# A change to a kernel

A Trainium2 kernel in raw Bass. Each change is traced through the code before it is run; then its result is given, and at the end why.

## The inputs

From the reference program:

~~~python
D_MODEL = 1024
BATCH = 1
SEQ = 128
DEPTH = 1
DEC_BATCH = 1
DEC_SEQ = 1024
PAST_LEN = 256
GRID_W = 64
MIX_WIDTH = D_MODEL
HG_WIDTH = MIX_WIDTH // 2
HG_HEAD_DIM = 128
HG_HEADS = HG_WIDTH // HG_HEAD_DIM
ATT_WIDTH = MIX_WIDTH - HG_WIDTH
HEAD_DIM = 64
N_HEADS = ATT_WIDTH // HEAD_DIM
N_KV_HEADS = 2
KV_WIDTH = N_KV_HEADS * HEAD_DIM
IN_WIDTH = 5 * HG_WIDTH + ATT_WIDTH + 2 * KV_WIDTH
D_FF = 128 * ((8 * D_MODEL // 3 + 127) // 128)
CHUNK = 16
Q_BLOCK = 128
ROPE_THETA = 10000.0
N_MOD = 9
ALPHA = (2.0 * DEPTH) ** 0.25
BETA = (8.0 * DEPTH) ** -0.25
LN_EPS = 1e-6
RMS_EPS = 1e-6
f32 = jnp.float32
kernel_name = "hymba_hgrn2_gqa_macaron_deepnorm_prefix_dit_step"
_drawn_inputs = setup_inputs
def setup_inputs(seed: int = 0) -> dict:
    key = jax.random.key(seed)
    ks = jax.random.split(key, 24)
    nrm = lambda k, shape, scale: scale * jax.random.normal(k, shape, f32)
    d = D_MODEL
    col_scale = jnp.ones((IN_WIDTH,), f32)
    col_scale = col_scale.at[HG_WIDTH:2 * HG_WIDTH].set(BETA).at[IN_WIDTH - KV_WIDTH:].set(BETA)
    return {
        "x_prompt": nrm(ks[0], (BATCH, SEQ, d), 1.0),
        "x_sample": nrm(ks[1], (DEC_BATCH, DEC_SEQ, d), 1.0),
        "cache_k": nrm(ks[2], (DEC_BATCH, DEPTH, PAST_LEN, N_KV_HEADS, HEAD_DIM), 1.0),
        "cache_v": nrm(ks[3], (DEC_BATCH, DEPTH, PAST_LEN, N_KV_HEADS, HEAD_DIM), 0.5),
        "state_hgrn_fwd": nrm(ks[4], (DEC_BATCH, DEPTH, HG_HEADS, HG_HEAD_DIM, HG_HEAD_DIM), 0.5),
        "state_hgrn_bwd": nrm(ks[5], (DEC_BATCH, DEPTH, HG_HEADS, HG_HEAD_DIM, HG_HEAD_DIM), 0.5),
        "c": nrm(ks[6], (DEC_BATCH, d), 1.0),
        "c_ctx": nrm(ks[7], (d,), 1.0),
        "w_mod": nrm(ks[8], (DEPTH, d, N_MOD * d), 0.5 * d ** -0.5),
        "b_mod": nrm(ks[9], (DEPTH, N_MOD * d), 0.02),
        "w_ffn1_in": nrm(ks[10], (DEPTH, d, 2 * D_FF), BETA * d ** -0.5),
        "w_ffn1_out": nrm(ks[11], (DEPTH, D_FF, d), BETA * D_FF ** -0.5),
        "w_ffn2_in": nrm(ks[12], (DEPTH, d, 2 * D_FF), BETA * d ** -0.5),
        "w_ffn2_out": nrm(ks[13], (DEPTH, D_FF, d), BETA * D_FF ** -0.5),
        "w_in": nrm(ks[14], (DEPTH, d, IN_WIDTH), d ** -0.5) * col_scale,
        "w_out": nrm(ks[15], (DEPTH, MIX_WIDTH, d), BETA * MIX_WIDTH ** -0.5),
        "q_norm_g": 1.0 + nrm(ks[16], (DEPTH, HEAD_DIM), 0.05),
        "k_norm_g": 1.0 + nrm(ks[17], (DEPTH, HEAD_DIM), 0.05),
        "hg_norm_g": 1.0 + nrm(ks[18], (DEPTH, HG_WIDTH), 0.05),
        "lb_logits_fwd": nrm(ks[19], (DEPTH + 1, HG_WIDTH), 0.5),
        "lb_logits_bwd": nrm(ks[20], (DEPTH + 1, HG_WIDTH), 0.5),
        "ln_g": 1.0 + nrm(ks[21], (DEPTH, 3, d), 0.05),
        "ln_b": nrm(ks[22], (DEPTH, 3, d), 0.02),
    }
def setup_inputs(seed=0):
    import zlib
    import numpy as np
    out = dict(_drawn_inputs(seed))
    spreads = {}
    factors = {'cache_k': 8.0,
     'cache_v': 8.0,
     'state_hgrn_fwd': 8.0,
     'state_hgrn_bwd': 8.0,
     'w_ffn1_in': 3.286,
     'w_ffn1_out': 3.288,
     'w_ffn2_in': 3.384,
     'w_ffn2_out': 3.376,
     'q_norm_g': 8.0,
     'hg_norm_g': 8.0}
    for name, (base, spread) in spreads.items():
        noise = np.random.default_rng([zlib.crc32(name.encode()), seed]).standard_normal(out[name].shape)
        drawn = base * np.exp(spread * noise) if base else spread * noise
        out[name] = __import__('jax').numpy.asarray(drawn.astype(out[name].dtype))
    for name, factor in factors.items():
        out[name] = (out[name] * factor).astype(out[name].dtype)
    return out
~~~

## The kernel

This version passes the check below. Parts that the changes do not touch are left out, as marked.

~~~python
from contextlib import ExitStack
import numpy as np
import concourse.bass as bass
from concourse import mybir
ALU = mybir.AluOpType
ACT = mybir.ActivationFunctionType
F32 = mybir.dt.float32
F16 = mybir.dt.float16
F32R = mybir.dt.float32r
I32 = mybir.dt.int32
AX_X = mybir.AxisListType.X
P = 128
# ... lines 13 to 16 left out
NT = TOK // P
CTX_T = N_LAT // P
# ... lines 19 to 26 left out
HGH = 4
NH, NKV, DH = 8, 2, 64
QW, KVW = NH * DH, NKV * DH
# ... lines 30 to 42 left out
PASSES = ((0, 0), (0, 1), (1, 0))
# ... lines 44 to 55 left out
        self.eng, self.sem, self.n = eng, sem, 0
# ... lines 57 to 61 left out
    def begin(self, i, per, before=0):
# ... lines 63 to 76 left out
    return nc.vector.tensor_reduce(out, x, AX_X, ALU.max, apply_absolute_value=True)
class Feed:
    def __init__(self, K, ctx, nc, tag, src, tmp, banks, scale_i, shift_i):
        self.K, self.nc, self.src, self.tmp, self.banks = K, nc, src, tmp, banks
        self.scale_i, self.shift_i = scale_i, shift_i
        sem = lambda n: K.semaphore(f"{tag}_{n}")
        self.turned, self.affine, self.hi, self.lo = sem("turned"), sem("affine"), sem("feed_hi"), sem("feed_lo")
# ... lines 84 to 92 left out
    def turn(self, pe, wait_chunk):
        for c in range(NCH):
            wait_chunk(c)
            for k in range(KT):
                self.turn_piece(pe, c, k)
    def scale(self, act, chunks=range(NCH)):
        K, nc, nb = self.K, self.nc, len(self.banks)
# ... lines 100 to 114 left out
        K, nc = self.K, self.nc
# ... lines 116 to 122 left out
        self.K, self.nc, self.ln_i, self.gate_i = K, nc, ln_i, gate_i
        self.res_src, self.out_dst, self.gB, self.bB, self.xo = res_src, out_dst, gB, bB, xo
        sem = lambda n: K.semaphore(f"{tag}_{n}")
# ... lines 126 to 131 left out
        self.gates, self.rows = sem("gate_rows_loaded"), sem("ln_rows_loaded")
# ... lines 133 to 136 left out
        K = self.K
# ... lines 138 to 175 left out
    def unit(self, dve, t, Y):
        dve.wait_ge(self.bn, t + 1)
        dve.wait_ge(self.rstd, t + 1)
        nc = self.nc
        nc.vector.tensor_scalar(Y[:, t, :], Y[:, t, :], self.mv[:, t, 0:1], self.rs[:, t:t + 1],
                                ALU.subtract, ALU.mult).then_inc(self.z, 1)
        if t == 0:
            dve.wait_ge(self.rows, 32)
        else:
            dve.wait_ge(self.stored, 16 * t)
        dve.wait_ge(self.z, t + 1)
        self.link(nc.vector.tensor_tensor(self.xo, Y[:, t, :], self.gB, ALU.mult))
        nc.vector.tensor_tensor(self.xo, self.xo, self.bB, ALU.add).then_inc(self.xo_done, 1)
# ... lines 189 to 204 left out
        self.K, self.nc = K, nc
        sem = lambda n: K.semaphore(f"mod_{n}")
# ... lines 207 to 230 left out
        K, rows1, rows2 = self.K, self.rows1, self.rows2
        turned = lambda a: a.rearrange("(j p) -> j p", p=P)
# ... lines 233 to 269 left out
        nc, K = self.nc, self.K
# ... lines 271 to 281 left out
        nc, K = self.nc, self.K
# ... lines 283 to 323 left out
        K = self.K
# ... lines 325 to 337 left out
        nc, K = self.nc, self.K
# ... lines 339 to 342 left out
        for i, c0 in enumerate((C_LBF, C_LBB)):
# ... lines 344 to 348 left out
        nc, K, link, bounds = self.nc, self.K, self.link, self.bounds
# ... lines 350 to 361 left out
    def step(self, dve, n):
        nc = self.nc
        g, s = n // self.STEPS, n % self.STEPS
        k, v = s // 2, s % 2
        load = 4 * g + k // 2
        w = self.ring[load % 4][:, k % 2, :]
        acc, factor = self.acc[:, v, :], self.silu[:, k, v:v + 1]
        if v == 0 and k % 2 == 0:
            dve.wait_ge(self.w_in[load % 4], 16 * (load // 4 + 3))
        if s == 0:
            if g:
                dve.wait_ge(self.summed, g)
            if self.ORDER[g] in self.ROWS:
                dve.wait_ge(self.base_in, 16 * (self.ROWS.index(self.ORDER[g]) + 1))
        if s >= 2:
            dve.wait_ge(self.stepped, n - 1)
            ins = nc.vector.scalar_tensor_tensor(acc, w, factor, acc, ALU.mult, ALU.add)
        elif self.ORDER[g] in self.ROWS:
            ins = nc.vector.scalar_tensor_tensor(acc, w, factor, self.base[:], ALU.mult, ALU.add)
        else:
            ins = nc.vector.tensor_scalar(acc, w, factor, None, ALU.mult)
        ins.then_inc(self.stepped, 1)
    def late_columns(self, dve):
        nc, K, M, link, bounds, ncol = self.nc, self.K, self.K.mod, self.link, self.bounds, self.ncol
# ... lines 386 to 411 left out
        nc, K, link, bounds = self.nc, self.K, self.link, self.bounds
# ... lines 413 to 419 left out
def ffn_phase(nc, K, place, banks, tag, w_in, w_out, res_src, out_dst, gate_i, ln_i, feed_i, unit_i, first=False):
    with ExitStack() as ctx:
        sem = lambda n: K.semaphore(f"{tag}_{n}")
# ... lines 423 to 446 left out
        pa, pu, py = banks[0:2], banks[2:4], banks[4:7]
# ... lines 448 to 457 left out
        block = ctx.enter_context(nc.Block())
# ... lines 459 to 715 left out
        def _(dve):
# ... lines 717 to 776 left out
            def add(i, t, fresh=False):
                for half in range(2):
# ... lines 779 to 783 left out
                    else:
                        ins = nc.vector.scalar_tensor_tensor(dst, py[m % 3], hq[:], dst, ALU.mult, ALU.add)
# ... lines 786 to 900 left out
        def _(gp):
            if mod:
                mod.constants(gp)
            norm.pool(gp)
def qkv_phase(nc, K, place, banks):
    NH10 = NH + NKV
    with ExitStack() as ctx:
        sem = lambda n: K.semaphore(f"qkv_{n}")
# ... lines 909 to 922 left out
        hi, lo, acc, left = sem("w_hi"), sem("w_lo"), sem("accumulated"), sem("left_psum")
# ... lines 924 to 927 left out
        block = ctx.enter_context(nc.Block())
        @block.sync
        def _(sp):
            def load(m):
                col = pieces[m]
                sp.dma_start(wraw[m % 2][:], wv[:, :, col:col + W]).then_inc(raw_in[m % 2], 16)
            load(0)
            load(1)
            sp.dma_start(g[:, 0, :], K.q_g.broadcast_to([P, DH])).then_inc(consts, 16)
            sp.dma_start(g[:, 1, :], K.k_g.broadcast_to([P, DH])).then_inc(consts, 16)
            for i in range(2):
                sp.dma_start(tab[:, i], K.rope[i].rearrange("(t p) d -> p t d", p=P)).then_inc(consts, 16)
            sp.wait_ge(lo, 1)
            load(2)
            sp.wait_ge(left, 3 * NT)
            sp.dma_start(K.new_v, K.V[:, CTX_T, :]).then_inc(cached, 16)
            sp.wait_ge(roped, NT)
            sp.dma_start(K.new_k, K.QK[:, CTX_T, QW:]).then_inc(cached, 16)
            sp.wait_ge(cached, 32)
        @block.tensor
        def _(pe):
# ... lines 949 to 953 left out
            for m in range(NP):
                pe.wait_ge(lo, m + 1)
# ... lines 956 to 970 left out
        def _(act):
            for m in range(len(pieces)):
# ... lines 973 to 975 left out
                nc.scalar.activation(w[m % 2][0][:], wraw[m % 2][:], ACT.Copy, scale=ws[:, m:m + 1]).then_inc(hi, 1)
                if m >= 1:
                    for t in range(NT):
                        u = (m - 1) * NT + t
                        act.wait_ge(acc, u + 1)
                        nc.scalar.activation(K.QK[:, t, (m - 1) * W:m * W], banks[u % 4][:, 0:W], ACT.Copy,
                                             scale=winv[:, m - 1:m]).then_inc(left, 1)
            m = NP - 1
            for t in range(NT + 1):
                if t < NT:
# ... lines 986 to 988 left out
                    nc.scalar.activation(K.V[:, t, :], banks[u % 4][:, KVW:W], ACT.Copy, scale=winv[:, m:m + 1]).then_inc(left, 1)
# ... lines 990 to 992 left out
                    nc.scalar.activation(sq[t % 2][:], K.QK[:, t, :], ACT.Square).then_inc(squared, 1)
        @block.gpsimd
        def _(gp):
            link = Chain(gp, pchain)
            link(nc.gpsimd.memset(half[:], -0.5))
            for t in range(NT):
                gp.wait_ge(summed, t + 1)
                link(nc.gpsimd.tensor_scalar(ss[:, t, :], ss[:, t, :], 1.0 / DH, EPS, ALU.mult, ALU.add))
                nc.gpsimd.tensor_tensor(ss[:, t, :], ss[:, t, :], half[:], ALU.pow).then_inc(rstd, 1)
        @block.vector
        def _(dve):
# ... lines 1004 to 1009 left out
            for m in range(NP):
                dve.wait_ge(w_spread, m + 1)
                link(nc.vector.tensor_reduce(wmax[:, m:m + 1], p_spread[m][:, 0:P], AX_X, ALU.max))
                power_of_two(nc, link, wmax[:, m:m + 1], wq[:, m:m + 1], ws[:, m:m + 1])
                nc.vector.tensor_tensor(winv[:, m:m + 1], wq[:, m:m + 1], K.unit_a[:, 1:2], ALU.mult).then_inc(w_scale, 1)
                dve.wait_ge(hi, m + 1)
                nc.vector.scalar_tensor_tensor(w[m % 2][1][:], wraw[m % 2][:], ws[:, m:m + 1], w[m % 2][0][:],
                                               ALU.mult, ALU.subtract).then_inc(lo, 1)
# ... lines 1018 to 1020 left out
            def normed(t):
                dve.wait_ge(rstd, t + 1)
                x = K.QK[:, t, :].rearrange("p (h d) -> p h d", d=DH)
                link(nc.vector.tensor_tensor(x, x, ss[:, t, :].unsqueeze(2).broadcast_to([P, NH10, DH]), ALU.mult))
                for i, a, b in ((0, 0, NH), (1, NH, NH10)):
                    ins = nc.vector.tensor_tensor(x[:, a:b, :], x[:, a:b, :], g[:, i, :].unsqueeze(1).broadcast_to([P, b - a, DH]), ALU.mult)
                    link(ins)
                cos = tab[:, 0, t, :].unsqueeze(1).broadcast_to([P, NH10, DH])
                A, B = ra[:].rearrange("p (h d) -> p h d", d=DH), rb[:].rearrange("p (h c s e) -> p h c s e", h=NH10, c=2, s=2)
                link(nc.vector.tensor_tensor(A, x, cos, ALU.mult))
                x5 = K.QK[:, t, :].rearrange("p (h c s e) -> p h c s e", h=NH10, c=2, s=2)
                sin = tab[:, 1, t, :].rearrange("p (c s e) -> p c s e", c=2, s=2)
                for s in range(2):
                    link(nc.vector.tensor_tensor(B[:, :, :, s, :], x5[:, :, :, 1 - s, :],
                                                 sin[:, :, s, :].unsqueeze(1).broadcast_to([P, NH10, 2, DH // 4]), ALU.mult))
                nc.vector.tensor_tensor(K.QK[:, t, :], ra[:], rb[:], ALU.add).then_inc(roped, 1)
                dve.wait_ge(roped, t + 1)
            for t in range(NT + 1):
                if t < NT:
                    dve.wait_ge(squared, t + 1)
                    nc.vector.tensor_reduce(ss[:, t, :], sq[t % 2][:].rearrange("p (h d) -> p h d", d=DH), AX_X, ALU.add).then_inc(summed, 1)
                if t >= 1:
                    normed(t - 1)
def attention_phase(nc, K, place, banks):
    HPK = NH // NKV
    with ExitStack() as ctx:
        sem = lambda n: K.semaphore(f"att_{n}")
# ... lines 1048 to 1270 stand in the diff
    with ExitStack() as ctx:
        sem = lambda n: K.semaphore(f"scan_{n}")
        raw = place("scan_w_raw", [P, 5, KT, P])
        W = [[place(f"scan_w_{s}_{x}", [P, KT, P], F16) for x in ("hi", "lo")] for s in range(2)]
        rmax, wmax, wq, ws, winv = (place(f"scan_w_{n}", [P, 5]) for n in ("row_max", "max", "unit", "scale", "inverse"))
        spread = place("scan_w_max_spread", [P, 5 * P])
        q, acc = place("scan_q", [P, TOK]), place("scan_out", [P, TOK])
        v, v_next = place("scan_v", [P, NT, P]), place("scan_v_next", [P, NT, P])
        B = [[place(f"scan_buf_{d}_{i}", [P, TOK]) for i in range(4)] for d in range(2)]
        kb = place("ke_blocks", [P, 4, 4, P])
        S = place("states", [P, NSC, P])
        am = [place(f"weights_{i}", [P, 4 * P]) for i in range(2)]
        reset = place("scan_reset", [P, CH])
        mask = [place(f"mask_{d}", [P, P]) for d in range(2)]
        ones = place("ones", [P, P])
        zero = place("zero_state", [P, P])
        init = [place(f"init_state_{d}", [P, P]) for d in range(2)]
        fin = [place(f"final_state_{d}", [P, P]) for d in range(2)]
        sc = [place(f"chunk_sums_{d}", [P, 3, NSC]) for d in range(2)]
        lb = place("lower_bounds", [P, 3, 2, HGH])
        cur = place("head_cols", [P, 7])
# ... lines 1292 to 1304 left out
        COLS = [HGW, 4 * HGW, 0, 2 * HGW, 3 * HGW]
        FIRST = [0, NT, NT + NCH, NT + 2 * NCH, NT + 3 * NCH]
        NBLK, NU = len(COLS), NT + 4 * NCH
# ... lines 1308 to 1327 left out
        block = ctx.enter_context(nc.Block())
        @block.sync
        def _(sp):
            def initial(h):
                for d, src in enumerate((K.state_f, K.state_b)):
                    sp.dma_start(init[d][:], src[bass.ds(h, 1)].rearrange("o k v -> (o k) v")).then_inc(init_in, 16)
            def final(h):
                for d, dst in enumerate((K.new_f, K.new_b)):
                    sp.dma_start(dst[bass.ds(h, 1)].rearrange("o k v -> (o k) v"), fin[d][:]).then_inc(stored, 16)
            def load(h, b):
                sp.dma_start(raw[:, b], wv[:, :, COLS[b] + h * P:COLS[b] + (h + 1) * P]).then_inc(raw_in, 16)
            def spread_max(h):
# ... lines 1340 to 1342 left out
                sp.dma_start(spread[:], K.spread[0:5, :].rearrange("j p -> (j p)").unsqueeze(0).broadcast_to([P, NBLK * P])).then_inc(w_spread, 16)
# ... lines 1344 to 1365 left out
        def _(gp):
            link = Chain(gp, pchain)
            link(nc.gpsimd.memset(kb[:], 0.0))
            link(nc.gpsimd.memset(zero[:], 0.0))
            link(nc.gpsimd.memset(ones[:], 1.0))
            link(nc.gpsimd.memset(reset[:], 1.0))
            link(nc.gpsimd.memset(view_chunks(reset)[:, :, 0:1], 0.0))
            for d in range(2):
                m3 = view_chunks(mask[d])
                link(nc.gpsimd.memset(mask[d][:], 1.0))
                link(nc.gpsimd.affine_select(out=m3, in_=m3, compare_op=ALU.is_ge, fill=0.0, base=0,
                                             pattern=[[-SCAN, CPT], [0, SCAN]], channel_multiplier=1))
                link(nc.gpsimd.affine_select(out=m3, in_=m3, compare_op=ALU.is_ge, fill=0.0, base=SCAN - 1,
                                             pattern=[[SCAN, CPT], [0, SCAN]], channel_multiplier=-1))
                s = (1, -1)[d]
                link(nc.gpsimd.affine_select(out=mask[d][:], in_=mask[d][:], compare_op=ALU.is_ge, fill=0.0, base=0,
                                             pattern=[[s, P]], channel_multiplier=-s))
            gp.sem_inc(ready, 1)
        @block.tensor
        def _(pe):
# ... lines 1386 to 1403 left out
            def turn(h, d, r):
                R = h * RPH + 3 * d + r
                if r == 0:
                    pe.wait_ge(factors, h * 2 + d + 1)
                pe.wait_ge(kb_s, R + 1)
                for j, t in enumerate(rounds[d][r]):
                    last = nc.tensor.transpose(tr[:, j * P:(j + 1) * P], B[d][0][:, t * P:(t + 1) * P], K.ident[:])
                last.then_inc(kt_s, 1)
            def scan_round(h, d, r, nxt):
                _, Bq, Bi, Bd = B[d]
                tiles = rounds[d][r]
# ... lines 1415 to 1475 left out
        def _(act):
# ... lines 1477 to 1483 left out
            def evacuate(h, outputs):
                for u in outputs:
# ... lines 1486 to 1488 left out
                    if b == V_:
                        if i == 0:
                            act.wait_ge(v_ok, h + 1)
                        ins = nc.scalar.activation(v_next[:, i, :], proj[u % 3][:, 0:P], ACT.Copy, scale=winv[:, b:b + 1])
                    else:
# ... lines 1494 to 1496 left out
                        ins = nc.scalar.activation(dst, proj[u % 3][:, 0:CH], ACT.Sigmoid if b >= F0 else ACT.Silu,
                                                   scale=winv[:, b:b + 1])
# ... lines 1499 to 1516 left out
            def blocks(h, d, r):
                tiles = rounds[d][r]
# ... lines 1519 to 1521 left out
                for c in range(CPT):
                    rows = slice(c * SCAN, (c + 1) * SCAN)
# ... lines 1524 to 1735 left out
def mix_out_phase(nc, K, place, banks):
    with ExitStack() as ctx:
        sem = lambda n: K.semaphore(f"mixout_{n}")
        Y = K.Y
# ... lines 1740 to 1747 left out
        py = K.wide[2:4]
# ... lines 1749 to 1753 left out
        block = ctx.enter_context(nc.Block())
        @block.sync
        def _(sp):
            sp.dma_start(raw[:], wv).then_inc(raw_in, 16)
            norm.load(sp, lambda: None)
        @block.tensor
        def _(pe):
            pe.wait_ge(o_max, 1)
            spread_max(nc, K, banks[0][:, 0:P], otop[:]).then_inc(o_spread, 1)
            for t in range(NT):
                if t >= 2:
                    pe.wait_ge(y_taken, t - 1)
                n = 0
                for k in range(KT):
                    if t == 0:
                        pe.wait_ge(w_lo, k + 1)
                        pe.wait_ge(o_lo, k + 1)
                    for a, w in PASSES:
                        for half in range(2):
                            last = nc.tensor.matmul(py[t % 2][:, half * 512:(half + 1) * 512],
                                                    K.A[a][:, k, t * P:(t + 1) * P], wo[w][:, k, half * 512:(half + 1) * 512],
                                                    start=(n == 0), stop=(n == 3 * KT - 1))
                        n += 1
                last.then_inc(y_ready, 1)
            feed.turn(pe, lambda c: pe.wait_ge(norm.z, TPC * (c + 1)))
        @block.scalar
        def _(act):
            act.wait_ge(w_scale, 1)
            for k in range(KT):
                nc.scalar.activation(wo[0][:, k, :], raw[:, k, :], ACT.Copy, scale=ws[:, k:k + 1]).then_inc(w_hi, 1)
            act.wait_ge(o_scale, 1)
            for k in range(KT):
                nc.scalar.activation(K.A[0][:, k, :], K.O[:, k, :], ACT.Copy, scale=ofac[:, k:k + 1]).then_inc(o_hi, 1)
            feed.scale(act)
# ... lines 1788 to 1826 left out
        def _(gp):
            norm.pool(gp)
# ... lines 1829 to 1833 left out
    col = (n % GRID_W).astype(np.float32)[:, None] * inv
# ... lines 1835 to 1847 left out
    K.nc, K.held = nc, []
    place = Plan(nc, (nc.sbuf_base + 63) // 64 * 64)
    K.ident = place("ident", [P, P])
    K.mod = place("mod_cols", [P, 72, 2])
    K.cols = place("param_cols", [P, C_END])
    K.lbd = place("lb_logit_difference", [P, 2, HGH])
    K.unit_a = place("act_units", [P, 3])
    K.A = [place("act_hi", [P, KT, TOK], F16), place("act_lo", [P, KT, TOK], F16)]
    K.o_at = place.at
    K.Y = place("Y", [P, NT, D])
    phase = place.at
    mix = Plan(nc, K.o_at)
    K.O = mix("mix_out_T", [P, KT, TOK])
    mix_at = mix.at
    K.QK = mix("qk_rows", [P, NT, QW + KVW])
    K.V = mix("v_rows", [P, NT, KVW])
    att_at = mix.at
    K.scan_links = 91
    with ExitStack() as ctx:
        psum = ctx.enter_context(nc.psum_tensor("psum", [P, 4096], F32))
        K.score_banks = psum[:, 0:2560]
        K.wide = [psum[:, 1024 * i:1024 * (i + 1)] for i in range(4)]
        banks = [psum[:, 512 * i:512 * (i + 1)] for i in range(8)]
        K.mod_rows = nc.dram_tensor("mod_rows", (2, N_MOD * D), F32).ap()
        K.spread = nc.dram_tensor("partition_maxima", (8, P), F32).ap()
        x1 = nc.dram_tensor("x_after_1", (TOK, D), F32).ap()
        x2 = nc.dram_tensor("x_after_2", (TOK, D), F32).ap()
        K.x_rows = lambda t: K.x_sample[0, t * P:(t + 1) * P, :] if t < CTX_T else K.x_prompt[0]
        K.x1_rows = lambda t: x1[t * P:(t + 1) * P, :]
        K.x2_rows = lambda t: x2[t * P:(t + 1) * P, :]
# ... lines 1878 to 1898 left out
    K, arrays = Kernel(), {}
    def declare(attr, array):
        arrays["in_" + attr] = np.ascontiguousarray(array)
        K.__dict__[attr] = nc.dram_tensor("in_" + attr, arrays["in_" + attr].shape, F32, kind="ExternalInput").ap()
# ... lines 1903 to 1906 left out
        K.__dict__[name] = nc.dram_tensor("out_" + name, shape, F32, kind="ExternalOutput").ap()
    K.ln_g, K.ln_b = K.ln_g[0], K.ln_b[0]
    K.cache_k, K.cache_v = K.cache_k[0, 0], K.cache_v[0, 0]
    K.state_f, K.state_b = K.state_f[0, 0], K.state_b[0, 0]
    K.new_f, K.new_b = K.new_f[0, 0], K.new_b[0, 0]
    K.new_k = K.new_k[0, 0].rearrange("t h d -> t (h d)")
    K.new_v = K.new_v[0, 0].rearrange("t h d -> t (h d)")
# ... lines 1914 to 1916 left out
~~~

## The check

Each version is built for the chip and then run in the instruction-level simulator with its race detector on. The run must end, and the outputs must be finite and agree with the reference within bounds. A version can fail by a data race, a semaphore race, a deadlock, NaN or inf, wrong values, a read of memory that it has not written, or a refusal by the build. The simulator fills memory that was never written with NaN and refuses most reads of bytes that still belong to an earlier tile. The race detector takes semaphore waits and drains, with what follows from them, as order. Queue order serves between TensorE's matmuls and transposes, except in the row-tile case below; on another engine it does not order a compute instruction's write after an earlier compute instruction's read, whatever the distance. It also counts as data races, when nothing orders them, two engines on one PSUM bank and 32-partition quadrant, reads included; two matmuls from different row tiles of one tiling mode into one bank and quadrant; and two Pool instructions in which different Q7 cores both read or both write the same 16 partitions, the cores being counted from each operand's start partition. A wait on an engine's compute instruction covers its earlier compute instructions. Most reads of SBUF or PSUM bytes last written under another tensor's name are refused, padding included.

## Change 1, to the kernel above

~~~diff
--- before.py
+++ after.py
@@ -1048,223 +1048,335 @@
         NKT = 2 + NT
         LATK = 2 + CTX_T
         SC = DH ** -0.5
-        kT = [place(f"kT_{x}", [P, NKT * P], F32R) for x in ("hi", "lo")]
+        NPT = 4
+        NU = NT * NKV
+        ks = [place(f"k_stack_{kv}", [P, NKT * P], F32R) for kv in range(NKV)]
         vs = place("v_hi_lo", [P, NKT, NKV, 2, DH], F32R)
-        qs = place("q_stage", [P, HPK, NKV, DH])
-        qT = [place(f"qT_{x}", [P, HPK * P], F32R) for x in ("hi", "lo")]
+        qT = [[place(f"qT_{i}_{x}", [P, HPK * P], F32R) for x in ("hi", "lo")] for i in range(2)]
         spare = Plan(nc, K.o_at)
         pr = [[(spare if i == 0 and s < 3 else place)(f"probs_{i}_{s}", [P, LATK * P]) for s in range(HPK)] for i in range(2)]
         assert spare.at <= K.o_at + 4 * HGH * TOK
-        pt = [[place(f"probsT_{i}_{x}", [P, HPK * P], F32R) for x in ("hi", "lo")] for i in range(2)]
+        pt = [[place(f"probsT_{i}_{x}", [P, HPK * P], F32R) for x in ("hi", "lo")] for i in range(NPT)]
         ck, cv = place("cache_k_rows", [P, 2, KVW]), place("cache_v_rows", [P, 2, KVW])
-        nm = place("neg_max", [P, 2, HPK])
-        rsum = place("prob_sums", [P, 2, HPK])
-        rinv = place("prob_sum_inverse", [P, HPK])
-        rrow = place("inverse_rows", [DH, HPK * P])
+        low = place("score_min", [P, 2, HPK])
+        rsum, rinv = place("prob_sums", [P, 2, HPK]), place("prob_sum_inverse", [P, 2, HPK])
+        dg = [place(f"inverse_diagonal_{i}", [P, HPK, P]) for i in range(2)]
         lowh = place("pv_low_half", [DH, HPK * P])
-        osum = place("pv_sum", [DH, HPK * P])
         S5 = K.score_banks
         T = [banks[5], banks[6]]
         OB = banks[7]
-        cache_in, k_t, k_hi, k_lo, v_hi, v_lo = (sem(n) for n in ("cache_in", "k_turned", "k_hi", "k_lo", "v_hi", "v_lo"))
-        q_st, q_t, q_hi, q_lo = (sem(n) for n in ("q_staged", "q_turned", "q_hi", "q_lo"))
-        qk, mx, nmx, ex, rc = (sem(n) for n in ("scores", "max", "neg_max", "exp", "inverse"))
-        p_t, p_hi, p_lo, pv = (sem(n) for n in ("probs_turned", "probs_hi", "probs_lo", "pv"))
-        r_m, r_c, o_low, o_sum, o_out = (sem(n) for n in ("rows_made", "rows_copied", "low_copied", "o_summed", "o_out"))
+        cache_in, v_hi, v_lo, turned, hi, lo = (sem(n) for n in ("cache_in", "v_hi", "v_lo", "turned", "hi", "lo"))
+        s_main, s_tail, s_min, ex, inverse, diagonal = (
+            sem(n) for n in ("scores", "score_tails", "score_min", "exp", "inverse", "diagonal"))
+        pv, low_out, added = sem("pv"), sem("low_copied"), sem("o_added")
         block = ctx.enter_context(nc.Block())
-        ktile = lambda n: (ck[:, n, :] if n < 2 else K.QK[:, n - 2, QW:])
-        kbatches = [list(range(a, min(a + 4, NKT))) for a in range(0, NKT, 4)]
-        NU = CTX_T * NKV
-        def unit(t, kv):
-            if isinstance(t, int) and t == CTX_T:
-                return dict(t=t, kv=kv, u=NU + kv, kt=[NKT - 1], b0=NU * LATK + kv)
-            u = t * NKV + kv
-            return dict(t=t, kv=kv, u=u, kt=list(range(LATK)), b0=u * LATK)
-        def cuts(prev):
-            n = len(prev["kt"]) if prev else 0
-            edges = [-(-n * s // HPK) for s in range(HPK + 1)]
-            return [range(edges[s], edges[s + 1]) for s in range(HPK)]
-        def run(eng, step):
-            step(unit(0, 0), None, None)
-            step(unit(0, 1), unit(0, 0), None)
-            step(unit(1, 0), unit(0, 1), unit(0, 0))
-            with eng.Fori(1, CTX_T - 1, 1) as t:
-                step(unit(t, 1), unit(t, 0), unit(t - 1, 1))
-                step(unit(t + 1, 0), unit(t, 1), unit(t, 0))
-            L = CTX_T - 1
-            step(unit(L, 1), unit(L, 0), unit(L - 1, 1))
-            step(unit(CTX_T, 0), unit(L, 1), unit(L, 0))
-            step(unit(CTX_T, 1), unit(CTX_T, 0), unit(L, 1))
-            step(None, unit(CTX_T, 1), unit(CTX_T, 0))
-            step(None, None, unit(CTX_T, 1))
-        def score_pieces(cur, s):
-            if len(cur["kt"]) == 1:
-                return [((NKT - 1) * P, P, 1536 * (s % 2))]
-            if s % 2 == 0:
-                return [(0, 512, 0), (512, 512, 512), (1024, 256, 1024)]
-            return [(256, 512, 1536), (768, 512, 2048), (0, 256, 1280)]
-        def score_view(cur, s):
-            if len(cur["kt"]) == 1:
+        krows = lambda kt, kv: (ck[:, kt, kv * DH:(kv + 1) * DH] if kt < 2 else K.QK[:, kt - 2, QW + kv * DH:QW + (kv + 1) * DH])
+        twice = lambda rows: rows.unsqueeze(1).broadcast_to([P, 2, DH])
+        KB = [(0, 4), (4, 8), (8, NKT)]
+        def keys(u):
+            return range(LATK) if u < NKV * CTX_T else range(NKT - 1, NKT)
+        def full(u):
+            return u < NKV * CTX_T
+        tiles = [len(keys(u)) for u in range(NU)]
+        first = [sum(tiles[:u]) for u in range(NU + 1)]
+        turn_at, query_at, key_at = {}, {}, {}
+        n_turns = 0
+        for b in range(3):
+            key_at[0, b] = n_turns
+            n_turns += 1
+        query_at[0] = n_turns
+        n_turns += 1
+        for b in range(3):
+            key_at[1, b] = n_turns
+            n_turns += 1
+        query_at[1] = n_turns
+        n_turns += 1
+        for u in range(NU):
+            for n in range(LATK):
+                if n == 8 and u + 2 < NU:
+                    query_at[u + 2] = n_turns
+                    n_turns += 1
+                if n < tiles[u]:
+                    turn_at[u, n] = n_turns
+                    n_turns += 1
+        def score_view(u, s):
+            if not full(u):
                 return S5[:, 1536 * (s % 2):1536 * (s % 2) + P]
             return S5[:, 1280 * (s % 2):1280 * (s % 2) + LATK * P]
-        def needs_queries(cur):
-            return cur is not None and cur["kv"] == 0
         @block.sync
         def _(sp):
             sp.dma_start(ck[:], K.cache_k.rearrange("(t p) h d -> p t (h d)", p=P)).then_inc(cache_in, 16)
             sp.dma_start(cv[:], K.cache_v.rearrange("(t p) h d -> p t (h d)", p=P)).then_inc(cache_in, 16)
         @block.tensor
         def _(pe):
+            def bank_of(i):
+                if i >= 2:
+                    pe.wait_ge(lo, i - 1)
+                return T[i % 2]
+            def turn_keys(kv, b):
+                bank = bank_of(key_at[kv, b])
+                for j, kt in enumerate(range(*KB[b])):
+                    last = nc.tensor.matmul(bank[:, j * P:(j + 1) * P], twice(krows(kt, kv)), K.ident[:], start=True, stop=True)
+                last.then_inc(turned, 1)
+            def turn_queries(u):
+                if u >= NU:
+                    return
+                t, kv = u // NKV, u % NKV
+                bank = bank_of(query_at[u])
+                for j in range(HPK):
+                    h = kv * HPK + j
+                    last = nc.tensor.matmul(bank[:, j * P:(j + 1) * P], twice(K.QK[:, t, h * DH:(h + 1) * DH]), K.ident[:],
+                                            start=True, stop=True)
+                last.then_inc(turned, 1)
+            def scores(u, s, col, key, width):
+                for x in range(2):
+                    last = nc.tensor.matmul(S5[:, col:col + width], qT[u % 2][x][:, s * P:(s + 1) * P],
+                                            ks[u % NKV][:, key:key + width], start=(x == 0), stop=(x == 1))
+                return last
+            def main(u, s):
+                if not 0 <= u < NU:
+                    return
+                h = u * HPK + s
+                pe.wait_ge(lo, query_at[u] + 1)
+                if h >= 2:
+                    pe.wait_ge(ex, h - 1)
+                if not full(u):
+                    scores(u, s, 1536 * (s % 2), (NKT - 1) * P, P).then_inc(s_main, 1)
+                elif s % 2 == 0:
+                    scores(u, s, 0, 0, 512)
+                    scores(u, s, 512, 512, 512).then_inc(s_main, 1)
+                else:
+                    scores(u, s, 1536, 256, 512)
+                    scores(u, s, 2048, 768, 512).then_inc(s_main, 1)
+            def tails(u, pair):
+                if not 0 <= u < NU or not full(u):
+                    return
+                h = u * HPK + 2 * pair
+                pe.wait_ge(lo, query_at[u] + 1)
+                if h:
+                    pe.wait_ge(ex, h)
+                scores(u, 2 * pair, 1024, 1024, 256)
+                scores(u, 2 * pair + 1, 1280, 0, 256).then_inc(s_tail, 1)
+            def turn(u, n):
+                if u < 0 or n >= tiles[u]:
+                    return
+                if n == 0:
+                    pe.wait_ge(diagonal, u + 1)
+                bank = bank_of(turn_at[u, n])
+                for j in range(HPK):
+                    last = nc.tensor.matmul(bank[:, j * P:(j + 1) * P], pr[u % 2][j][:, n * P:(n + 1) * P], dg[u % 2][:, j, :],
+                                            start=True, stop=True)
+                last.then_inc(turned, 1)
+            def values(u, n):
+                if u < 0 or n >= tiles[u]:
+                    return
+                g = first[u] + n
+                pe.wait_ge(lo, turn_at[u, n] + 1)
+                if n == 0 and u:
+                    pe.wait_ge(added, u)
+                v = vs[:, keys(u)[n], u % NKV].rearrange("p x d -> p (x d)")
+                for x in range(2):
+                    last = nc.tensor.matmul(OB, v, pt[g % NPT][x][:], start=(n == 0 and x == 0),
+                                            stop=(n == tiles[u] - 1 and x == 1))
+                last.then_inc(pv, 1)
             pe.wait_ge(cache_in, 32)
-            for n, batch in enumerate(kbatches):
-                if n >= 2:
-                    pe.wait_ge(k_lo, n - 1)
-                for i, kt in enumerate(batch):
-                    last = nc.tensor.transpose(T[n % 2][:, i * P:(i + 1) * P], ktile(kt), K.ident[:])
-                last.then_inc(k_t, 1)
-            pe.wait_ge(k_lo, len(kbatches))
+            for b in range(3):
+                turn_keys(0, b)
+            turn_queries(0)
+            turn_keys(1, 0)
+            tails(0, 0)
+            main(0, 0)
+            turn_keys(1, 1)
+            main(0, 1)
+            turn_keys(1, 2)
+            turn_queries(1)
+            main(0, 2)
+            tails(0, 1)
+            main(0, 3)
+            pe.wait_ge(lo, key_at[1, 2] + 1)
             pe.wait_ge(v_lo, 2)
-            def values(prev, n):
-                pe.wait_ge(p_lo, prev["b0"] + n + 3)
-                if n == 0:
-                    pe.wait_ge(o_sum, prev["u"] + 1)
-                cnt = len(prev["kt"])
-                for x in range(2):
-                    last = nc.tensor.matmul(OB, vs[:, prev["kt"][n], prev["kv"]].rearrange("p x d -> p (x d)"), pt[n % 2][x][:],
-                                            start=(n == 0 and x == 0), stop=(n == cnt - 1 and x == 1))
-                last.then_inc(pv, 1)
-            def turn(prev, n):
-                if n == 0:
-                    pe.wait_ge(ex, (prev["u"] + 1) * HPK + 2)
-                    pe.wait_ge(p_lo, prev["b0"] + 2)
-                else:
-                    pe.wait_ge(p_lo, prev["b0"] + n + 1)
-                if n == 1:
-                    pe.wait_ge(r_c, prev["u"] + 1)
-                for j in range(HPK):
-                    last = nc.tensor.transpose(T[n % 2][:, j * P:(j + 1) * P],
-                                               pr[prev["kv"]][j][:, n * P:(n + 1) * P], K.ident[:])
-                last.then_inc(p_t, 1)
-                if n >= 1:
-                    values(prev, n - 1)
-            def step(cur, prev, fin):
-                if needs_queries(cur):
-                    pe.wait_ge(q_st, cur["t"] + 1)
-                    for j in range(HPK):
-                        last = nc.tensor.transpose(T[0][:, j * P:(j + 1) * P], qs[:, j].rearrange("p k d -> p (k d)"), K.ident[:])
-                    last.then_inc(q_t, 1)
-                    pe.wait_ge(q_lo, cur["t"] + 1)
-                for s, blocks in enumerate(cuts(prev)):
-                    if cur:
-                        a0, a1 = cur["kv"] * DH, (cur["kv"] + 1) * DH
-                        for i, (key, width, col) in enumerate(score_pieces(cur, s)):
-                            if i == 0:
-                                pe.wait_ge(ex, cur["u"] * HPK + s + 1)
-                            if i == 2:
-                                pe.wait_ge(ex, cur["u"] * HPK + s + 2)
-                            for n, (a, b) in enumerate(PASSES):
-                                last = nc.tensor.matmul(S5[:, col:col + width], qT[a][a0:a1, s * P:(s + 1) * P],
-                                                        kT[b][a0:a1, key:key + width], start=(n == 0), stop=(n == 2))
-                        last.then_inc(qk, 1)
-                    if prev:
-                        for n in blocks:
-                            turn(prev, n)
-                if prev:
-                    values(prev, len(prev["kt"]) - 1)
-                    pe.wait_ge(rc, prev["u"] + 1)
-                    pe.wait_ge(r_c, prev["u"] + 1)
-                    for j in range(HPK):
-                        last = nc.tensor.matmul(T[1][0:DH, j * P:(j + 1) * P], rinv[:, j:j + 1].broadcast_to([P, DH]),
-                                                K.ident[:], start=True, stop=True)
-                    last.then_inc(r_m, 1)
-            run(pe, step)
+            tails(1, 0)
+            main(1, 0)
+            for u in range(NU):
+                turn(u, 0)
+                main(u + 1, 1)
+                turn(u, 1)
+                main(u + 1, 2)
+                turn(u, 2)
+                values(u, 0)
+                turn(u, 3)
+                values(u, 1)
+                tails(u + 1, 1)
+                turn(u, 4)
+                turn(u, 5)
+                values(u, 2)
+                main(u + 1, 3)
+                turn(u, 6)
+                values(u, 3)
+                turn(u, 7)
+                values(u, 4)
+                values(u, 5)
+                turn_queries(u + 2)
+                values(u, 6)
+                turn(u, 8)
+                values(u, 7)
+                turn(u, 9)
+                tails(u + 2, 0)
+                main(u + 2, 0)
+                values(u, 8)
+                values(u, 9)
         @block.scalar
         def _(act):
-            act.sem_inc(ex, 2)
-            act.sem_inc(r_c, 1)
+            def keys_hi(kv, b):
+                i = key_at[kv, b]
+                c0, wd = KB[b][0] * P, (KB[b][1] - KB[b][0]) * P
+                act.wait_ge(turned, i + 1)
+                nc.scalar.activation(ks[kv][:, c0:c0 + wd], T[i % 2][:, 0:wd], ACT.Copy).then_inc(hi, 1)
+            def queries_hi(u):
+                if u >= NU:
+                    return
+                i = query_at[u]
+                act.wait_ge(turned, i + 1)
+                nc.scalar.activation(qT[u % 2][0][:], T[i % 2], ACT.Copy, scale=-SC).then_inc(hi, 1)
+            def probs_hi(u, n):
+                if n >= tiles[u]:
+                    return
+                i, g = turn_at[u, n], first[u] + n
+                act.wait_ge(turned, i + 1)
+                if g >= NPT:
+                    act.wait_ge(pv, g - NPT + 1)
+                nc.scalar.activation(pt[g % NPT][0][:], T[i % 2], ACT.Copy).then_inc(hi, 1)
+            def exponents(u, s):
+                if u >= NU:
+                    return
+                act.wait_ge(s_min, u * HPK + s + 1)
+                if s == 0 and u >= 2:
+                    act.wait_ge(turned, turn_at[u - 2, tiles[u - 2] - 1] + 1)
+                nc.scalar.activation(pr[u % 2][s][:, 0:tiles[u] * P], score_view(u, s), ACT.Exp, bias=low[:, u % 2, s:s + 1],
+                                     scale=-1.0, accum_out=rsum[:, u % 2, s:s + 1]).then_inc(ex, 1)
+            def low_half(u):
+                act.wait_ge(pv, first[u + 1])
+                if u:
+                    act.wait_ge(added, u)
+                nc.scalar.copy(lowh[:], OB[DH:P, :]).then_inc(low_out, 1)
+            for b in range(3):
+                keys_hi(0, b)
+            queries_hi(0)
+            keys_hi(1, 0)
+            exponents(0, 0)
+            keys_hi(1, 1)
+            exponents(0, 1)
+            keys_hi(1, 2)
+            queries_hi(1)
+            exponents(0, 2)
             act.wait_ge(cache_in, 32)
             nc.scalar.activation(vs[:, 0:2, :, 0, :], cv[:].rearrange("p t (h d) -> p t h d", h=NKV), ACT.Copy).then_inc(v_hi, 1)
             nc.scalar.activation(vs[:, 2:NKT, :, 0, :], K.V[:].rearrange("p t (h d) -> p t h d", h=NKV), ACT.Copy).then_inc(v_hi, 1)
-            for n, batch in enumerate(kbatches):
-                act.wait_ge(k_t, n + 1)
-                c0, wd = batch[0] * P, len(batch) * P
-                nc.scalar.activation(kT[0][:, c0:c0 + wd], T[n % 2][:, 0:wd], ACT.Copy).then_inc(k_hi, 1)
-            def step(cur, prev, fin):
-                if needs_queries(cur):
-                    act.wait_ge(q_t, cur["t"] + 1)
-                    nc.scalar.activation(qT[0][:], T[0], ACT.Copy).then_inc(q_hi, 1)
-                for s, blocks in enumerate(cuts(prev)):
-                    for n in blocks:
-                        act.wait_ge(p_t, prev["b0"] + n + 1)
-                        act.wait_ge(pv, prev["b0"] + (n + 1 if len(prev["kt"]) > 1 else 2))
-                        nc.scalar.activation(pt[n % 2][0][:], T[n % 2], ACT.Copy).then_inc(p_hi, 1)
-                    if cur:
-                        act.wait_ge(nmx, cur["u"] * HPK + s + 1)
-                        nc.scalar.activation(pr[cur["kv"]][s][:, 0:len(cur["kt"]) * P], score_view(cur, s), ACT.Exp,
-                                             bias=nm[:, cur["kv"], s:s + 1], scale=SC,
-                                             accum_out=rsum[:, cur["kv"], s:s + 1]).then_inc(ex, 1)
-                if prev:
-                    act.wait_ge(r_m, prev["u"] + 2)
-                    act.wait_ge(o_out, prev["u"] + 1)
-                    nc.scalar.copy(rrow[:], T[1][0:DH, :]).then_inc(r_c, 1)
-                    act.wait_ge(pv, prev["b0"] + len(prev["kt"]) + 2)
-                    nc.scalar.copy(lowh[:], OB[DH:P, :]).then_inc(o_low, 1)
-            run(act, step)
+            exponents(0, 3)
+            exponents(1, 0)
+            for u in range(NU):
+                probs_hi(u, 0)
+                probs_hi(u, 1)
+                probs_hi(u, 2)
+                exponents(u + 1, 1)
+                probs_hi(u, 3)
+                probs_hi(u, 4)
+                probs_hi(u, 5)
+                exponents(u + 1, 2)
+                probs_hi(u, 6)
+                probs_hi(u, 7)
+                exponents(u + 1, 3)
+                queries_hi(u + 2)
+                probs_hi(u, 8)
+                probs_hi(u, 9)
+                low_half(u)
+                exponents(u + 2, 0)
         @block.vector
         def _(dve):
-            for s, credit in ((p_lo, 2), (pv, 2), (o_sum, 1), (r_m, 1), (o_out, 1)):
-                dve.sem_inc(s, credit)
+            def keys_lo(kv, b):
+                i = key_at[kv, b]
+                c0, wd = KB[b][0] * P, (KB[b][1] - KB[b][0]) * P
+                dve.wait_ge(hi, i + 1)
+                nc.vector.tensor_tensor(ks[kv][DH:P, c0:c0 + wd], T[i % 2][DH:P, 0:wd], ks[kv][DH:P, c0:c0 + wd].bitcast(F32),
+                                        ALU.subtract).then_inc(lo, 1)
+            def queries_lo(u):
+                if u >= NU:
+                    return
+                i = query_at[u]
+                dve.wait_ge(hi, i + 1)
+                nc.vector.scalar_tensor_tensor(qT[u % 2][1][:], T[i % 2], -SC, qT[u % 2][0][:].bitcast(F32),
+                                               ALU.mult, ALU.subtract).then_inc(lo, 1)
+            def probs_lo(u, n):
+                if n >= tiles[u]:
+                    return
+                i, g = turn_at[u, n], first[u] + n
+                dve.wait_ge(hi, i + 1)
+                nc.vector.tensor_tensor(pt[g % NPT][1][:], T[i % 2], pt[g % NPT][0][:].bitcast(F32), ALU.subtract).then_inc(lo, 1)
+            def least(u, s):
+                if u >= NU:
+                    return
+                h = u * HPK + s
+                dve.wait_ge(s_main, h + 1)
+                if full(u):
+                    dve.wait_ge(s_tail, 2 * u + s // 2 + 1)
+                if s % 2:
+                    dve.wait_ge(ex, h)
+                nc.vector.tensor_reduce(low[:, u % 2, s:s + 1], score_view(u, s), AX_X, ALU.min).then_inc(s_min, 1)
+            def inverses(u):
+                if u >= NU:
+                    return
+                dve.wait_ge(ex, (u + 1) * HPK)
+                nc.vector.reciprocal(rinv[:, u % 2, :], rsum[:, u % 2, :]).then_inc(inverse, 1)
+            def add_halves(u):
+                dve.wait_ge(low_out, u + 1)
+                kt0, t = HGH + 2 * (u % NKV), u // NKV
+                for par in range(2):
+                    heads = lambda x: x.rearrange("p (a b q) -> p a b q", b=2, q=P)[:, :, par, :]
+                    last = nc.vector.tensor_tensor(K.O[par * DH:(par + 1) * DH, kt0:kt0 + 2, t * P:(t + 1) * P],
+                                                   heads(OB[0:DH, :]), heads(lowh[:]), ALU.add)
+                last.then_inc(added, 1)
+            for b in range(3):
+                keys_lo(0, b)
+            queries_lo(0)
+            keys_lo(1, 0)
+            least(0, 0)
+            keys_lo(1, 1)
+            least(0, 1)
+            keys_lo(1, 2)
+            queries_lo(1)
+            least(0, 2)
+            least(0, 3)
             dve.wait_ge(v_hi, 2)
             nc.vector.tensor_tensor(vs[:, 0:2, :, 1, :], cv[:].rearrange("p t (h d) -> p t h d", h=NKV),
                                     vs[:, 0:2, :, 0, :].bitcast(F32), ALU.subtract).then_inc(v_lo, 1)
             nc.vector.tensor_tensor(vs[:, 2:NKT, :, 1, :], K.V[:].rearrange("p t (h d) -> p t h d", h=NKV),
                                     vs[:, 2:NKT, :, 0, :].bitcast(F32), ALU.subtract).then_inc(v_lo, 1)
-            for n, batch in enumerate(kbatches):
-                dve.wait_ge(k_hi, n + 1)
-                c0, wd = batch[0] * P, len(batch) * P
-                nc.vector.tensor_tensor(kT[1][:, c0:c0 + wd], T[n % 2][:, 0:wd], kT[0][:, c0:c0 + wd].bitcast(F32),
-                                        ALU.subtract).then_inc(k_lo, 1)
-            def stage(t):
-                if not (isinstance(t, int) and t == 0):
-                    dve.wait_ge(q_t, t)
-                q4 = K.QK[:, bass.ds(t, 1), 0:QW].rearrange("p o (k j d) -> p o k j d", k=NKV, j=HPK)
-                for kv in range(NKV):
-                    ins = nc.vector.tensor_copy(qs[:, :, kv, :], q4[:, 0, kv, :, :])
-                ins.then_inc(q_st, 1)
-            def step(cur, prev, fin):
-                if needs_queries(cur):
-                    stage(cur["t"])
-                    dve.wait_ge(q_hi, cur["t"] + 1)
-                    nc.vector.tensor_tensor(qT[1][:], T[0], qT[0][:].bitcast(F32), ALU.subtract).then_inc(q_lo, 1)
-                for s, blocks in enumerate(cuts(prev)):
-                    if prev and s == 0:
-                        dve.wait_ge(ex, (prev["u"] + 1) * HPK + 2)
-                        dve.wait_ge(r_m, prev["u"] + 1)
-                        nc.vector.reciprocal(rinv[:], rsum[:, prev["kv"], :]).then_inc(rc, 1)
-                    if cur:
-                        h = cur["u"] * HPK + s
-                        dve.wait_ge(qk, h + 1)
-                        m = nm[:, cur["kv"], s:s + 1]
-                        nc.vector.reduce_max(m, score_view(cur, s), AX_X).then_inc(mx, 1)
-                        dve.wait_ge(mx, h + 1)
-                        nc.vector.tensor_scalar(m, m, -SC, None, ALU.mult).then_inc(nmx, 1)
-                    if fin and s == 0:
-                        dve.wait_ge(o_low, fin["u"] + 1)
-                        nc.vector.tensor_tensor(osum[:], OB[0:DH, :], lowh[:], ALU.add).then_inc(o_sum, 1)
-                        dve.wait_ge(o_sum, fin["u"] + 2)
-                        dve.wait_ge(r_c, fin["u"] + 2)
-                        kt0 = HGH + 2 * fin["kv"]
-                        for par in range(2):
-                            v = lambda x: x[:].rearrange("p (a b q) -> p a b q", b=2, q=P)[:, :, par, :]
-                            last = nc.vector.tensor_tensor(K.O[par * DH:(par + 1) * DH, kt0:kt0 + 2, bass.ds(fin["t"] * P, P)],
-                                                           v(osum), v(rrow), ALU.mult)
-                        last.then_inc(o_out, 1)
-                        dve.wait_ge(o_out, fin["u"] + 2)
-                    for n in blocks:
-                        dve.wait_ge(p_hi, prev["b0"] + n + 1)
-                        nc.vector.tensor_tensor(pt[n % 2][1][:], T[n % 2], pt[n % 2][0][:].bitcast(F32),
-                                                ALU.subtract).then_inc(p_lo, 1)
-            run(dve, step)
+            inverses(0)
+            least(1, 0)
+            for u in range(NU):
+                probs_lo(u, 0)
+                least(u + 1, 1)
+                probs_lo(u, 1)
+                probs_lo(u, 2)
+                probs_lo(u, 3)
+                least(u + 1, 2)
+                probs_lo(u, 4)
+                probs_lo(u, 5)
+                least(u + 1, 3)
+                probs_lo(u, 6)
+                probs_lo(u, 7)
+                inverses(u + 1)
+                queries_lo(u + 2)
+                probs_lo(u, 8)
+                probs_lo(u, 9)
+                least(u + 2, 0)
+                add_halves(u)
+        @block.gpsimd
+        def _(gp):
+            for u in range(NU):
+                gp.wait_ge(inverse, u + 1)
+                nc.gpsimd.tensor_tensor(dg[u % 2][:], K.ident[:].unsqueeze(1).broadcast_to([P, HPK, P]),
+                                        rinv[:, u % 2, :].unsqueeze(2).broadcast_to([P, HPK, P]), ALU.mult).then_inc(diagonal, 1)
 def view_chunks(x):
     return x[:].rearrange("p (c s) -> p c s", s=SCAN)
 def hgrn_phase(nc, K, place, banks):
~~~

### Trace

1. Hunk contents, in order.
- Allocations: `ks` replaces `kT`; `qT` and `dg` get two slots, `pt` four; `low` replaces `nm`; `qs`, `rrow`, `osum` go.
- Semaphores: `turned`/`hi`/`lo` count all T-bank turns; `s_main`, `s_tail`, `s_min`, `inverse`, `diagonal`, `added` are new; the credits go.
- Tables: `turn_at`, `query_at`, `key_at`, `tiles`, `first`.
- PE, ACT and DVE schedules are unrolled over 18 units; a Pool block builds `dg`.

2. Sizes. NT = 9, CTX_T = 8, NKT = 11, LATK = 10, NU = 18. Units 0..15 have 10 tiles, units 16 and 17 one. Growth: `qT` +4096, `pt` +8192, `dg` +4096, minus `qs` 2048, `rrow` 2048, `osum` 2048, about 10 KiB. The persistent tiles up to `att_at` are roughly 103 KiB plus small columns; the attention tiles are about 81 KB. That is well under 208 KiB if the phase sits there. The spare part is 3*5120 = 15360 <= 18432 bytes.

3. Turn order. Indices: keys(0) are 0,1,2; query 0 is 3; keys(1) are 4,5,6; query 1 is 7. Unit 0 has turns 8..15, query 2 at 16, turns 17 and 18. PE calls `turn_queries(u + 2)` after `turn(u, 7)` and before `turn(u, 8)`. ACT and DVE place their query calls between tiles 7 and 8. In unit 15, query 17 comes at n = 8; units 16 and 17 add one turn each. Every queue increments in index order, so index i matches count i+1.

4. T banks. PE writes T[i%2] after `pe.wait_ge(lo, i - 1)`, so turn i-2 was consumed by DVE; DVE waited `hi`, hence ACT read it too. ACT reads after `turned`, DVE after `hi`. No two engines share bank 5 or 6.

5. Score arithmetic. `twice` puts 64 key columns in both halves of 128 output partitions. ACT writes rounded k in all rows; DVE replaces rows 64..127 by T minus hi. Contracting 128 rows with q duplicated gives q*(k_hi+k_lo), for both q parts. Queries carry -SC, so the score is -SC*qk and its minimum is minus the maximum. `scale=-1.0` with bias `low` gives SC*qk - max, which is at most 0. `queries_lo` computes T*(-SC) - hi, consistent.

6. Score layout. Even heads: keys 0..1023 in columns 0..1023 (banks 0,1), tail 1024..1279 in bank 2. Odd heads: tail keys 0..255 at 1280, keys 256..767 at 1536, 768..1279 at 2048 (banks 3,4). `score_view` at 1280 reads them in order. The prompt tile uses key column 1280, width 128, in bank 0 or 3; `KB[2]` reaches tile 10, so it is written.

7. Do engines meet in bank 2? `tails` waits `ex >= h` for both earlier heads. DVE's odd `least` waits `ex >= h`, so the even head's exp has finished; an even `least` needs the new `s_tail`, which followed the odd exp. Banks 0,1 or 3,4 are rewritten by `main` after `ex >= h - 1`, that is head h-2. At unit 16, head 64 in bank 0 follows head 62; head 65 in bank 3 waits ex >= 64, covering head 63. Each of these closes. Two start groups in bank 2 run one after the other and each finishes, so the PSUM page's warning on interleaved first_mm groups is not met.

8. Startup deadlock? PE: keys(0), query 0, keys(1,0), tail and main(0,0). ACT's exp(0,0) needs `s_min` 1; DVE gets there after `keys_lo(1, 0)`, whose turn precedes it. PE `main(0, 2)` needs ex 1, `tails(0, 1)` ex 2; ACT reaches exp(0,1) after key turn 5, already issued. DVE's least(0,3) needs ex 3; exp(0,2) follows queries_hi(1), then `v_hi` follows. PE's `v_lo` wait is met after least(0,3), and `tails(1, 0)` needs ex 4 from exp(0,3), which does not need PE again. This runs through.

9. Middle unit u. `tails(u+1,1)` needs ex 4u+6 = exp(u+1,1); that needs least(u+1,1) after probs_lo 0 and `main(u+1,1)` after turn 0. Turns 4,5 need lo of 2,3; DVE has them before least(u+1,2), whose tails precede turn 4. least(u+1,3) needs exp(u+1,2), issued after probs_hi 5. `inverses(u+1)` needs exp(u+1,3), behind probs_hi 7, whose turn needs lo 5. turn 9 needs the query's lo, after `inverses`. `tails(u+2,0)` needs ex 4u+8, already issued. least(u+2,0) precedes add_halves(u) on DVE, and PE's main(u+2,0) precedes values 8,9. No cycle.

10. Last units. Unit 16: main(17,3) needs ex 70 = exp(17,1), after probs_hi(16,0); least(17,1) after probs_lo(16,0). `values(16, 0)` needs added 16 from unit 15. Unit 17 guards return for 18 and 19. Finishes.

11. Is `pt` overwritten early? ACT waits `pv >= g - 3`, so values(g-4) finished; n = 4 needs values(u,0), issued before turn 4; n = 9 needs values 5, before turn 9. DVE's low write follows `hi`. `qT[u%2]` is rewritten after turn_queries(u+2), behind main(u+1,3) on PE. `pr` slots wait on the last turn of u-2; s = 1..3 follow on that queue.

12. Small buffers. `low[u%2]`: least for u waits `s_main`, which PE issued after ex >= h-1, covering exp of u-2. `rsum`: exp(u+2,0) waits `s_min` of a DVE instruction behind inverses(u). `rinv`: inverses(u+2) waits exps that follow turn(u,0), which waited `diagonal`. `dg[u%2]`: Pool for u+2 waits inverse, behind exp(u+2,3), behind main(u+2,3), issued after turn(u,9). Each has a chain.

13. Output. dg is ident times rinv per row, so the turn gives normalised transposed probabilities. OB's halves hold the two v parts; `low_half` waits all `pv`, `add_halves` waits `low_out`, next values waits `added`, and ACT rewrites `lowh` after `added >= u`. Head j goes to kt0 + j//2, half j%2, as the removed code did.

14. Legality. The Pool product touches SBUF only. `keys_lo` has one PSUM and one SBUF input. The stationary operand `twice(...)` is a [P,2,64] pattern with step 0 over 128 columns, from dim 0 partitions; the SBUF page puts all later dims as element steps, so the encoding has room. Whether a builder check objects to its three dims is not shown by any printed line.

15. No race, wait cycle or numeric slip follows from the lines. The riskiest new access is the shared bank 2, closed by `if s % 2: dve.wait_ge(ex, h)` and `pe.wait_ge(ex, h)` in `tails`. A pass is forecast; residual risk lies in the stationary operand's form.

Verdict before the run: it passes the check (chance of passing: 87 in 100).

### Result

The version was refused by the build.

~~~text
AssertionError: matmul: the stationary operand (lhsT) lowers to [[256, 128], [0, 2], [1, 64]], which must be a [K, M] pattern with exactly one free dimension (got 3 dims including the partition dim); slice or rearrange lhsT so its free dims merge (the compiler back end: "RHS AP can only have one free dimension")
  line 1993, in program: attention_phase(nc, K, Plan(nc, att_at), banks)
  line 1110, in attention_phase: @block.tensor
  line 1184, in _: turn_keys(0, b)
  line 1119, in turn_keys: last = nc.tensor.matmul(bank[:, j * P:(j + 1) * P], twice(krows(kt, kv)), K.ident[:], start=True, stop=True)
~~~

## Trying a fix

Step 14 raised this risk: a stationary `twice(...)` whose step 0 leaves three dims. The message's `[0, 2], [1, 64]` is that pattern, at line 1119 under `turn_keys(0, b)`; `turn_queries` repeats it. A repair can supply both 64-row output copies from one-free-dimension stationaries; two matmuls need no new buffer.

~~~diff
--- before.py
+++ after.py
@@ -1072,5 +1072,5 @@
         block = ctx.enter_context(nc.Block())
         krows = lambda kt, kv: (ck[:, kt, kv * DH:(kv + 1) * DH] if kt < 2 else K.QK[:, kt - 2, QW + kv * DH:QW + (kv + 1) * DH])
-        twice = lambda rows: rows.unsqueeze(1).broadcast_to([P, 2, DH])
+        halves = (slice(0, DH), slice(DH, P))
         KB = [(0, 4), (4, 8), (8, NKT)]
         def keys(u):
@@ -1117,5 +1117,6 @@
                 bank = bank_of(key_at[kv, b])
                 for j, kt in enumerate(range(*KB[b])):
-                    last = nc.tensor.matmul(bank[:, j * P:(j + 1) * P], twice(krows(kt, kv)), K.ident[:], start=True, stop=True)
+                    for half in halves:
+                        last = nc.tensor.matmul(bank[half, j * P:(j + 1) * P], krows(kt, kv), K.ident[:], start=True, stop=True)
                 last.then_inc(turned, 1)
             def turn_queries(u):
@@ -1126,6 +1127,7 @@
                 for j in range(HPK):
                     h = kv * HPK + j
-                    last = nc.tensor.matmul(bank[:, j * P:(j + 1) * P], twice(K.QK[:, t, h * DH:(h + 1) * DH]), K.ident[:],
-                                            start=True, stop=True)
+                    for half in halves:
+                        last = nc.tensor.matmul(bank[half, j * P:(j + 1) * P], K.QK[:, t, h * DH:(h + 1) * DH], K.ident[:],
+                                                start=True, stop=True)
                 last.then_inc(turned, 1)
             def scores(u, s, col, key, width):
~~~

Each stationary is now `[P, 64]` with one free dimension, and the two outputs fill partitions 0 to 63 and 64 to 127. Both contract all 128 rows, so there is one row tile, and nothing accumulates. `turned` still rises once per batch, on the last matmul, so no count or space total moves. The new risk is how the build takes an fp32 output starting at partition 64; a fault hidden behind the refusal is the other. Passing is likelier than not. Chance of passing: 80 in 100.

The patched version passed the check.

The run confirms that the build takes the 64-column stationaries and an fp32 output that starts at partition 64, and that no second fault shows in the check; the patched version was not run on a chip. The patch cures the fault and adds no wait. It gives up filling 128 rows with one matmul: each key tile and each query head now takes two. The three hunks ran together, so none is proven alone.

## Why change 1 failed

The deciding rule comes from the build: outside the DoubleRow modes, TensorE's stationary operand must reduce to one free dimension. Two dimensions with counts above 1 merge only if the outer step equals the inner length times the inner step, and a repeat's step of 0 cannot equal 64. Before the change the queries were staged in `qs`, whose slice `qs[:, j].rearrange("p k d -> p (k d)")` is contiguous, and the keys were turned straight from `ktile(kt)`, a plain run of 128 columns.

On a chip. The build refuses this version, so no program exists and nothing reaches a chip.

The trace in hindsight. Step 14 is where the trace went wrong. It picked out the right operand and then let it through because "the encoding has room". The SBUF page's pattern of several dimensions describes operands in general, while the build holds the stationary operand, outside the DoubleRow modes, to one free dimension.

The step closed on the absence of a printed builder rule, and step 15 kept only a residual risk.

The removed code gave a hint before the run: it copied the queries into `qs` with `tensor_copy` before turning them. Its one broadcast stationary, `rinv[:, j:j + 1].broadcast_to([P, DH])`, also has a single free dimension. The TensorE page likewise describes the weights by one column step, though only among its Fast Weight Load constraints. Testing whether steps 0 and 1 merge over lengths 2 and 64 would have exposed the new form.

Step 2 overstates one sum. The large persistent tiles come to 101,888 bytes (`ident`, the two of `K.A`, `K.O`, `K.QK` and `K.V`), which is about 99.5 KiB and not 103 KiB, and the conclusion that the phase fits is unaffected. The patched version keeps the waits, the turn order and the T banks of steps 3 to 12, and it passed.

To carry over. When a change feeds a broadcast or sliced view to TensorE as the stationary operand, outside the DoubleRow modes, write out its [step, count] pairs and check that the free dimensions merge into one. A step-0 repeat in front of a run of 64 does not merge. Two matmuls with the plain 64-column slice, one into each half of the output partitions, give the same duplicate.
